# PE and ScalarE expert path: which PSUM banks the token gather alternates between, and the PE waits in front of the first gather of each layer

A Trainium2 kernel in raw Bass, reviewed for correctness before it was run.

## The reference

~~~python
import jax, jax.numpy as jnp
from jax import lax
import numpy as np
D_MODEL = 1024
BATCH = 1
SEQ = 256
DEPTH = 2
CHUNK = 64
MEM_LEN = 256
EPS = 1e-6
ROPE_THETA = 10000.0
MIX_WIDTH = D_MODEL // 2
A_HEAD_DIM = 64
A_HEADS = MIX_WIDTH // A_HEAD_DIM
A_KV_HEADS = A_HEADS // 4
A_WINDOW = 128
A_WIN_CHUNKS = A_WINDOW // CHUNK
B_BLOCK = 128
B_GROUPS = 4
B_GROUP_DIM = MIX_WIDTH // B_GROUPS
C_GROUPS = 8
C_CONV = 3
N_BRANCH = 3
X_HEADS = 4
X_HEAD_DIM = D_MODEL // X_HEADS
N_GROUPS = 4
EXPERTS_PER_GROUP = 8
N_EXPERTS = N_GROUPS * EXPERTS_PER_GROUP
TOP_K = 2
EXPERT_FF = D_MODEL // 2
MOE_BLOCK = 128
IN_WIDTHS = (A_HEADS * A_HEAD_DIM, A_KV_HEADS * A_HEAD_DIM, A_KV_HEADS * A_HEAD_DIM,
             MIX_WIDTH, MIX_WIDTH, MIX_WIDTH, MIX_WIDTH, MIX_WIDTH, N_BRANCH * D_MODEL)
IN_TOTAL = (A_HEADS + 2 * A_KV_HEADS) * A_HEAD_DIM + 5 * MIX_WIDTH + N_BRANCH * D_MODEL
kernel_name = 'hybrid_chunk_causal_swa_gmlp_shortconv_hmoe'
def rms_norm(x, g):
    xf = x.astype(jnp.float32)
    y = xf * lax.rsqrt(jnp.mean(xf * xf, axis=-1, keepdims=True) + EPS)
    return (y * g.astype(jnp.float32)).astype(x.dtype)
def split_columns(p):
    outs = []
    start = 0
    for w in IN_WIDTHS:
        outs.append(p[..., start:start + w])
        start += w
    return outs
def apply_rope(t, positions):
    half = t.shape[-1] // 2
    inv = ROPE_THETA ** (-jnp.arange(half, dtype=jnp.float32) / half)
    ang = positions.astype(jnp.float32)[..., None] * inv
    cos = jnp.cos(ang)[:, :, None, :]
    sin = jnp.sin(ang)[:, :, None, :]
    tf = t.astype(jnp.float32)
    t1, t2 = tf[..., :half], tf[..., half:]
    return jnp.concatenate([t1 * cos - t2 * sin, t2 * cos + t1 * sin], axis=-1).astype(t.dtype)
def sliding_window_gqa(q, k, v, sinks):
    bsz, seq = q.shape[0], q.shape[1]
    nc = seq // CHUNK
    grp = A_HEADS // A_KV_HEADS
    kw = A_WIN_CHUNKS * CHUNK
    qc = q.reshape(bsz, nc, CHUNK, A_KV_HEADS, grp, A_HEAD_DIM)
    lead = (A_WIN_CHUNKS - 1) * CHUNK
    pad = ((0, 0), (lead, 0), (0, 0), (0, 0))
    kp = jnp.pad(k, pad).reshape(bsz, nc + A_WIN_CHUNKS - 1, CHUNK, A_KV_HEADS, A_HEAD_DIM)
    vp = jnp.pad(v, pad).reshape(bsz, nc + A_WIN_CHUNKS - 1, CHUNK, A_KV_HEADS, A_HEAD_DIM)
    kb = jnp.concatenate([kp[:, j:j + nc] for j in range(A_WIN_CHUNKS)], axis=2)
    vb = jnp.concatenate([vp[:, j:j + nc] for j in range(A_WIN_CHUNKS)], axis=2)
    key_chunk = jnp.arange(nc)[:, None] - (A_WIN_CHUNKS - 1) + jnp.arange(kw)[None, :] // CHUNK
    valid = key_chunk >= 0
    s = jnp.einsum('bcqhgd,bckhd->bchgqk', qc, kb).astype(jnp.float32) * (A_HEAD_DIM ** -0.5)
    s = jnp.where(valid[None, :, None, None, None, :], s, -1e30)
    sink = jnp.broadcast_to(sinks.astype(jnp.float32).reshape(1, 1, A_KV_HEADS, grp, 1, 1),
                            s.shape[:-1] + (1,))
    p = jax.nn.softmax(jnp.concatenate([s, sink], axis=-1), axis=-1)[..., :kw]
    o = jnp.einsum('bchgqk,bckhd->bcqhgd', p.astype(v.dtype), vb)
    return o.reshape(bsz, seq, A_HEADS * A_HEAD_DIM)
def spatial_gating(u, v, ln_g, ln_b, w_s, b_s):
    bsz, seq = u.shape[0], u.shape[1]
    nb = seq // B_BLOCK
    vg = v.reshape(bsz, seq, B_GROUPS, B_GROUP_DIM).astype(jnp.float32)
    mu = jnp.mean(vg, axis=-1, keepdims=True)
    var = jnp.mean(jnp.square(vg - mu), axis=-1, keepdims=True)
    vn = ((vg - mu) * lax.rsqrt(var + EPS) * ln_g.astype(jnp.float32).reshape(B_GROUPS, B_GROUP_DIM)
          + ln_b.astype(jnp.float32).reshape(B_GROUPS, B_GROUP_DIM))
    vn = vn.astype(u.dtype).reshape(bsz, nb, B_BLOCK, B_GROUPS, B_GROUP_DIM)
    pos_chunk = jnp.arange(B_BLOCK) // CHUNK
    mask = (pos_chunk[:, None] >= pos_chunk[None, :]).astype(w_s.dtype)
    mixed = jnp.einsum('gij,bnjgc->bnigc', w_s * mask, vn) + b_s.T[None, None, :, :, None]
    return u * mixed.reshape(bsz, seq, MIX_WIDTH)
def short_conv(cx, cb, cc, conv_w):
    z = cc * cx
    y = lax.conv_general_dilated(z, conv_w[:, None, :].astype(z.dtype), window_strides=(1,),
                                 padding=[(C_CONV - 1, 0)],
                                 dimension_numbers=('NWC', 'WIO', 'NWC'),
                                 feature_group_count=MIX_WIDTH)
    return cb * y
def memory_cross_attention(h, m, w_q, w_kv, w_o):
    bsz, seq = h.shape[0], h.shape[1]
    q = (h @ w_q).reshape(bsz, seq, X_HEADS, X_HEAD_DIM)
    kv = (m @ w_kv).reshape(bsz, m.shape[1], 2, X_HEADS, X_HEAD_DIM)
    k, v = kv[:, :, 0], kv[:, :, 1]
    s = jnp.einsum('bshd,bmhd->bhsm', q, k).astype(jnp.float32) * (X_HEAD_DIM ** -0.5)
    p = jax.nn.softmax(s, axis=-1).astype(v.dtype)
    o = jnp.einsum('bhsm,bmhd->bshd', p, v).reshape(bsz, seq, D_MODEL)
    return o @ w_o
def hierarchical_moe(h, w_rg, b_rg, w_re, b_re, w_e1, w_e2):
    bsz, seq, dm = h.shape
    n_tok = bsz * seq
    xt = h.reshape(n_tok, dm)
    pg = jax.nn.softmax((xt @ w_rg + b_rg).astype(jnp.float32), axis=-1)
    gv, gi = lax.top_k(pg, 1)
    g_w, g_idx = gv[:, 0], gi[:, 0]
    le = (xt @ w_re + b_re).astype(jnp.float32).reshape(n_tok, N_GROUPS, EXPERTS_PER_GROUP)
    le_sel = le[jnp.arange(n_tok), g_idx]
    tv, tj = lax.top_k(le_sel, TOP_K)
    w_top = jax.nn.softmax(tv, axis=-1) * g_w[:, None]
    e_id = g_idx[:, None] * EXPERTS_PER_GROUP + tj
    n_asg = n_tok * TOP_K
    a_e = e_id.reshape(n_asg).astype(jnp.int32)
    a_w = w_top.reshape(n_asg)
    a_t = jnp.repeat(jnp.arange(n_tok, dtype=jnp.int32), TOP_K)
    order = jnp.argsort(a_e, stable=True)
    s_e, s_t, s_w = a_e[order], a_t[order], a_w[order]
    counts = jnp.bincount(a_e, length=N_EXPERTS).astype(jnp.int32)
    starts = jnp.cumsum(counts) - counts
    padded = (counts + MOE_BLOCK - 1) // MOE_BLOCK * MOE_BLOCK
    pad_ends = jnp.cumsum(padded)
    pad_starts = pad_ends - padded
    dest = pad_starts[s_e] + (jnp.arange(n_asg, dtype=jnp.int32) - starts[s_e])
    n_blk = -(-n_asg // MOE_BLOCK) + N_EXPERTS
    n_slot = n_blk * MOE_BLOCK
    slot_t = jnp.full((n_slot,), n_tok, jnp.int32).at[dest].set(s_t)
    slot_w = jnp.zeros((n_slot,), xt.dtype).at[dest].set(s_w.astype(xt.dtype))
    blk_e = jnp.minimum(jnp.searchsorted(pad_ends, jnp.arange(n_blk, dtype=jnp.int32) * MOE_BLOCK,
                                         side='right'), N_EXPERTS - 1)
    x_pad = jnp.concatenate([xt, jnp.zeros((1, dm), xt.dtype)], axis=0)
    xs = x_pad[slot_t].reshape(n_blk, MOE_BLOCK, dm)
    def expert_block(args):
        xb, e = args
        gu = xb @ w_e1[e]
        return (jax.nn.silu(gu[:, :EXPERT_FF]) * gu[:, EXPERT_FF:]) @ w_e2[e]
    ys = lax.map(expert_block, (xs, blk_e)).reshape(n_slot, dm)
    y = jnp.zeros((n_tok + 1, dm), xt.dtype).at[slot_t].add(ys * slot_w[:, None])[:n_tok]
    return y.reshape(bsz, seq, dm)
def setup_inputs(seed: int = 0) -> dict:
    key = jax.random.key(seed)
    ks = jax.random.split(key, 27)
    L, D = DEPTH, D_MODEL
    def nrm(k, shape, scale):
        return jax.random.normal(k, shape, jnp.float32) * scale
    return {
        'x': nrm(ks[0], (BATCH, SEQ, D), 1.0),
        'mem': nrm(ks[1], (BATCH, MEM_LEN, D), 1.0),
        'positions': jnp.broadcast_to(jnp.arange(SEQ, dtype=jnp.int32), (BATCH, SEQ)),
        'mix_norm': 1.0 + nrm(ks[2], (L, D), 0.05),
        'w_in': nrm(ks[3], (L, D, IN_TOTAL), D ** -0.5),
        'b_gate': nrm(ks[4], (L, N_BRANCH * D), 0.1),
        'attn_sinks': nrm(ks[5], (L, A_HEADS), 0.5),
        'gmlp_ln_g': 1.0 + nrm(ks[6], (L, MIX_WIDTH), 0.05),
        'gmlp_ln_b': nrm(ks[7], (L, MIX_WIDTH), 0.02),
        'gmlp_w_s': nrm(ks[8], (L, B_GROUPS, B_BLOCK, B_BLOCK), B_BLOCK ** -0.5),
        'gmlp_b_s': 1.0 + nrm(ks[9], (L, B_GROUPS, B_BLOCK), 0.1),
        'conv_w': nrm(ks[10], (L, C_CONV, MIX_WIDTH), C_CONV ** -0.5),
        'w_branch': nrm(ks[11], (L, N_BRANCH, MIX_WIDTH, D), MIX_WIDTH ** -0.5),
        'w_out': nrm(ks[12], (L, D, D), D ** -0.5),
        'xattn_norm': 1.0 + nrm(ks[13], (L, D), 0.05),
        'mem_norm': 1.0 + nrm(ks[14], (L, D), 0.05),
        'w_xq': nrm(ks[15], (L, D, D), D ** -0.5),
        'w_xkv': nrm(ks[16], (L, D, 2 * D), D ** -0.5),
        'w_xo': nrm(ks[17], (L, D, D), D ** -0.5),
        'ffn_norm': 1.0 + nrm(ks[18], (L, D), 0.05),
        'w_router_group': nrm(ks[19], (L, D, N_GROUPS), D ** -0.5),
        'b_router_group': nrm(ks[20], (L, N_GROUPS), 0.01),
        'w_router_expert': nrm(ks[21], (L, D, N_EXPERTS), D ** -0.5),
        'b_router_expert': nrm(ks[22], (L, N_EXPERTS), 0.01),
        'w_expert_in': nrm(ks[23], (L, N_EXPERTS, D, 2 * EXPERT_FF), D ** -0.5),
        'w_expert_out': nrm(ks[24], (L, N_EXPERTS, EXPERT_FF, D), EXPERT_FF ** -0.5),
        'final_norm': 1.0 + nrm(ks[25], (D,), 0.05),
    }
def reference(x, mem, positions, mix_norm, w_in, b_gate, attn_sinks, gmlp_ln_g, gmlp_ln_b,
              gmlp_w_s, gmlp_b_s, conv_w, w_branch, w_out, xattn_norm, mem_norm, w_xq, w_xkv,
              w_xo, ffn_norm, w_router_group, b_router_group, w_router_expert, b_router_expert,
              w_expert_in, w_expert_out, final_norm):
    bsz, seq = x.shape[0], x.shape[1]
    for l in range(DEPTH):
        h = rms_norm(x, mix_norm[l])
        q, k, v, u, vg, cx, cb, cc, gl = split_columns(h @ w_in[l])
        q = apply_rope(q.reshape(bsz, seq, A_HEADS, A_HEAD_DIM), positions)
        k = apply_rope(k.reshape(bsz, seq, A_KV_HEADS, A_HEAD_DIM), positions)
        v = v.reshape(bsz, seq, A_KV_HEADS, A_HEAD_DIM)
        y_a = sliding_window_gqa(q, k, v, attn_sinks[l])
        y_b = spatial_gating(jax.nn.gelu(u), jax.nn.gelu(vg), gmlp_ln_g[l], gmlp_ln_b[l],
                             gmlp_w_s[l], gmlp_b_s[l])
        y_c = short_conv(cx, cb, cc, conv_w[l])
        gates = jax.nn.sigmoid((gl + b_gate[l]).astype(jnp.float32)).astype(x.dtype)
        gates = gates.reshape(bsz, seq, N_BRANCH, D_MODEL)
        merged = (gates[:, :, 0] * (y_a @ w_branch[l, 0])
                  + gates[:, :, 1] * (y_b @ w_branch[l, 1])
                  + gates[:, :, 2] * (y_c @ w_branch[l, 2]))
        x = x + merged @ w_out[l]
        x = x + memory_cross_attention(rms_norm(x, xattn_norm[l]), rms_norm(mem, mem_norm[l]),
                                       w_xq[l], w_xkv[l], w_xo[l])
        x = x + hierarchical_moe(rms_norm(x, ffn_norm[l]), w_router_group[l], b_router_group[l],
                                 w_router_expert[l], b_router_expert[l],
                                 w_expert_in[l], w_expert_out[l])
    return rms_norm(x, final_norm)
_drawn_inputs = setup_inputs
def setup_inputs(seed=0):
    import zlib
    import numpy as np
    out = dict(_drawn_inputs(seed))
    spreads = {}
    factors = {'attn_sinks': 8.0,
     'xattn_norm': 3.108,
     'mem_norm': 3.115,
     'b_router_expert': 2.929,
     'b_router_group': 3.493}
    for name, (base, spread) in spreads.items():
        noise = np.random.default_rng([zlib.crc32(name.encode()), seed]).standard_normal(out[name].shape)
        drawn = base * np.exp(spread * noise) if base else spread * noise
        out[name] = __import__('jax').numpy.asarray(drawn.astype(out[name].dtype))
    for name, factor in factors.items():
        out[name] = (out[name] * factor).astype(out[name].dtype)
    return out
~~~

## The kernel before

This version deadlocked:

~~~text
DeadlockException: Deadlock detected!
simulate(): machine quiescent with 19 timeline(s) still parked — deadlock:
  core 0 I-145: parked on SemWait { wait: SyncWait { sync_type: semaphore, id: 118, ant_name: Some("units_used"), wait_mode: sem_ge_imm, wait_value: Some(1), wait_reg: None }, receive_overhead_ns: 0 }
  core 0 I-15303: parked on SemWait { wait: SyncWait { sync_type: semaphore, id: 96, ant_name: Some("barrier_Pool_Activation_PE_DVE_SP_gather"), wait_mode: sem_ge_imm, wait_value: Some(4), wait_reg: None }, receive_overhead_ns: 8 }
  core 0 I-1713: parked on SemWait { wait: SyncWait { sync_type: semaphore, id: 211, ant_name: Some("gathered_main"), wait_mode: sem_ge_imm, wait_value: Some(1), wait_reg: None }, receive_overhead_ns: 8 }
  core 0 I-1715: parked on DeviceAcquire { device: Engine { engine: Activation, component: WAIT_STAGE }, role: OTHER, parts: DeviceParts { mask: 65535, mode: 0 } }
  core 0 I-1717: parked on DeviceAcquire { device: Engine { engine: Activation, component: WAIT_STAGE }, role: OTHER, parts: DeviceParts { mask: 65535, mode: 0 } }
  core 0 I-1719: parked on DeviceAcquire { device: Engine { engine: Activation, component: WAIT_STAGE }, role: OTHER, parts: DeviceParts { mask: 65535, mode: 0 } }
  core 0 I-1721: parked on DeviceAcquire { device: Engine { engine: Activation, component: WAIT_STAGE }, role: OTHER, parts: DeviceParts { mask: 65535, mode: 0 } }
[cut]
~~~

Parts that the change does not touch are left out, as marked.

~~~python
from contextlib import ExitStack
import numpy as np
import concourse.bass as bass
from concourse import mybir
F32 = mybir.dt.float32
F32R = mybir.dt.float32r
I32 = mybir.dt.int32
ALU = mybir.AluOpType
ACT = mybir.ActivationFunctionType
AX = mybir.AxisListType
P = 128
D = 1024
T = 256
L = 2
KC = D // P
TB = T // P
MW = 512
MC = MW // P
NE = 32
NG = 4
EPG = NE // NG
SL = 32
XB = (2 * T) // SL - 1
EPS = 1e-6
NEG = -1e30
R = 6
UNIT = 4096
SPARE = (3, 3)
EI = 8
TURNS = NE // EI
ROW_MIX, ROW_GATE, ROW_CONV, ROW_XN, ROW_MN, ROW_FF, ROW_FIN = 0, 8, 32, 44, 52, 60, 68
ROWS = 76
C_ID, C_TRI, C_ROT, C_SWAP, C_RSW, C_INV, C_IOTA, C_IDX, C_THR, C_END = 0, 128, 256, 384, 512, 640, 641, 898, 899, 906
KV_UNITS = ["xk0", "xk1", "xv0", "xv1"]
MIX_UNITS = (["q", "kv", "u", "vg", "cx", "cb", "cc"]
# ... lines 36 to 49 left out
UNIT_NO, FIRST_EXPERT, PIECES = plan_units()
PIECE_NO = {key: n for n, key in enumerate(PIECES)}
HI = 3
MIX_JOBS = ([("q", 2), ("k", 1), ("v", 1), ("u", 2), ("rot", 4), ("vg", 2), ("ws", 1), ("s", 4),
# ... lines 54 to 57 left out
KV_JOBS = [("xk", 4), ("xv", 4)]
KV_LOAD_BEHIND = (15, 36, 54, 72)
KV_CAST_IN = (7, 13, 19, 25)
KV_PIECE_IN = (8, 9, 14, 15, 20, 21, 26, 27)
def plan_jobs():
# ... lines 63 to 65 left out
    for layer in range(L):
        order += jobs(layer, ([("norm0", 1)] if layer else []) + MIX_JOBS)
        order += jobs(layer, [("moe", 4), ("place", 1), ("count", 1), ("start", 1), ("table", 1)])
        order += jobs(layer + 1, KV_JOBS) if layer + 1 < L else []
    order += jobs(L, [("norm0", 1), ("out", 4)])
    bank_of = {"xo": (0, 1, 4, 0), "htok": (5, 7, 2, 3), "router": 6, "moe": None, "place": 4, "count": 6, "start": 6, "table": 6}
    plan, used, at, held = {}, [0] * 8, 0, 0
    for key in order:
        early = key[0] > 0 and key[1] in ("xk", "xv")
        bank = 6 if early else bank_of.get(key[1], at % 8)
        if isinstance(bank, tuple):
            bank = bank[key[2]]
        if bank is None:
            bank, held = key[2], 4
        elif key[1] == "norm0":
            held = 0
        if key[1] not in bank_of and bank < held:
            bank = held
        plan[key] = [bank, 0, used[bank]]
        used[bank] += 1
        at = bank + 1
    ended = []
    for n, key in enumerate(order):
        if key[1] == "norm0" and key[0] > 0:
            ended += [(key[0] - 1, "moe", i) for i in range(4)]
        if key[1] != "moe":
# ... lines 92 to 95 left out
JOB = plan_jobs()
def jobs_before(layer, name, bank):
    keys = list(JOB)
    return sum(JOB[key][0] == bank for key in keys[:keys.index((layer, name, 0))])
def piece_job(layer, unit, half):
    if unit == "kv":
# ... lines 102 to 105 left out
def trunk(nc, A, out):
    with ExitStack() as ctx:
        def sb(name, shape, dt=F32):
            return ctx.enter_context(nc.sbuf_tensor(name, shape, dt))
        def sem(name):
            return ctx.enter_context(nc.semaphore(name))
# ... lines 112 to 116 left out
        AW = 10640
# ... lines 118 to 123 left out
        psum = ctx.enter_context(nc.psum_tensor("banks", [P, 8, 512], F32))
# ... lines 125 to 145 left out
        mhat_dram = nc.dram_tensor("mhat", (P, KC * T), F32).ap()
        kv_dram = nc.dram_tensor("kv", (L, 2, P, KC * T), F32).ap()
# ... lines 148 to 218 left out
        xprobT = region(8576, TB, 4, T)
        xTe = region(2048, KC, EI * SL)
        swt = region(4480, EI, T)
        selw = region(6528, TB, EI, 4 * SL)
        logit = region(8576, TB, NG + NE)
        rt = region(8660, 22, NE)
        place = region(9370, TB, NE)
        wtok = region(9434, TB, NE)
        mask = region(9498, TB, NE)
# ... lines 228 to 230 left out
        hhT = region(9882, P)
        sel = over("sel", arena_at, 10016, TB, EI, SL)
        ysb = stat[:, 0:T]
        slot_loaded = [sem(f"slot_loaded{i}") for i in range(R)]
# ... lines 235 to 241 left out
        def unit_at(layer, r):
            return r if r < R else r + SPARE[layer]
        bank_free = [sem(f"bank_free{i}") for i in range(8)]
        S = {n: sem(n) for n in (
            "acc_ready", "units_used", "act_step", "dve_step", "pool_step", "x_loaded", "mem_loaded", "cst_loaded", "small_loaded", "rows_loaded",
# ... lines 247 to 250 left out
            "mem_squared", "mem_rooted", "mem_diag_ready", "mem_rstd_ready", "mhat_ready", "mhat_stored", "mhat_loaded", "m_high", "m_ready", "next_kv_loaded", "stage_stored0", "stage_stored1",
            "qx_ready", "xs_shifted", "xs_exped", "xprob_ready", "xprobT_ready", "o_high", "o_ready", "htok_high", "htok_ready", "gff_loaded", "wr_scaled", "ssq_ready", "ssq_biased", "rms_ready", "rstd_ready", "r_shift",
            "r_exp", "mask_ready", "extra_ready", "span_ready", "table_ready", "out_ready", "stored", "zero_ready", "eps_ready",
            "w_high", "w_split")}
# ... lines 255 to 260 left out
        def piece_view(tensor, layer, unit, half):
            kc = MC if unit.startswith("br") else KC
            n = 256 if unit == "kv" else 512
            if layer and unit in KV_UNITS:
                flat = (spare_lo if tensor is w_lo else spare_unit)[:, 0:kc * n]
            else:
                flat = tensor[:, UNIT_NO[layer, unit] % R, 0:kc * n]
            return flat.rearrange("p (k n) -> p k n", k=kc)[:, :, half * 256:half * 256 + 256]
        def high_view(layer, unit, half):
            kc = MC if unit.startswith("br") else KC
            buffer = half if layer and unit in KV_UNITS else PIECE_NO[layer, unit, half] % HI
            return w_hi[:, buffer, 0:kc * 256].rearrange("p (k n) -> p k n", k=kc)
        def ahead_of(layer, unit, half, ahead):
# ... lines 274 to 276 left out
        def job_begin(pe, layer, name, i=0):
            bank, _, before = JOB[layer, name, i]
            if before:
                pe.wait_ge(bank_free[bank], before)
            return psum[:, bank, :]
        def job_wait(eng, layer, name, i=0):
            bank, ready, _ = JOB[layer, name, i]
            eng.wait_ge(S["acc_ready"], ready)
            return psum[:, bank, :]
        def free(layer, name, i=0):
            return bank_free[JOB[layer, name, i][0]]
        block = ctx.enter_context(nc.Block())
        @block.sync
        def _(sp):
# ... lines 291 to 330 left out
            for layer in range(L):
# ... lines 332 to 340 left out
                w2 = A["w_expert_out"][layer].rearrange("e (p k) n -> e p (k n)", p=P)
                def expert_unit(place, e, x, loaded):
                    src = w1[bass.ds(e, 1), x] if x < 2 else w2[bass.ds(e, 1)]
                    sp.dma_start(place, src.squeeze(0)).then_inc(loaded, 16)
                def ring_unit(n):
                    u, slot = expert_place(layer, n)
# ... lines 347 to 351 left out
                for n in range(R):
                    ring_unit(n)
                    if n == R - 1 and SPARE[layer] > 1:
                        sp.wait_ge(S["acc_ready"], piece_job(layer, "xo1", 1)[1])
                        spare_load(1)
# ... lines 357 to 382 left out
                X = extra_sems[layer]
# ... lines 384 to 409 left out
        def _(act):
# ... lines 411 to 419 left out
            def split_to(layer, unit, half, ahead=2):
                while split[0] <= ahead_of(layer, unit, half, ahead):
                    n = split[0]
                    key = PIECES[n]
                    early = lambda piece: piece[0] > 0 and piece[1] in KV_UNITS
                    if early(key):
                        j = KV_UNITS.index(key[1])
# ... lines 427 to 485 left out
            def memory_high(layer, memory, high):
                for k in range(KC):
                    post(act.activation(high[:, k, :], memory(k), ACT.Copy,
                                        scale=vec[:, layer, ROW_MN + k:ROW_MN + k + 1]), "m_high")
            def v_part(i):
                acc = two(job_wait(act, 0, "xv", i))
                for tb in range(TB):
                    post(act.activation(v_made[:, tb, i * 256:i * 256 + 256], acc[:, tb, :], ACT.Copy,
                                        scale=mem_rstd_tok[:, tb:tb + 1]), "kv_made")
                act.sem_inc(free(0, "xv", i), 1)
# ... lines 496 to 537 left out
            for layer in range(L):
# ... lines 539 to 647 left out
                        exps(1)
                    evac(layer, "xq", i, qxT[:, 2 * i:2 * i + 2, :], "qx_ready")
                    if i == 1:
                        split_to(layer, "xq0", 1)
                turned(0)
                turned(1)
                exps(2)
                exps(3)
                for i in range(4):
                    if i == 2:
                        turned(2)
                        turned(3)
                    acc = job_wait(act, layer, "xpv", i)
                    post(act.copy(h_hi[:, 2 * i:2 * i + 2, :], two(acc)), "o_high")
                for i in range(4):
                    split_to(layer, f"xo{i // 2}", i % 2)
                link(act.activation(small[:, 58:59], small[:, 95:96], ACT.Sqrt))
                token_roots(layer)
                act.wait_ge(S["rstd_ready"], layer + 1)
                for j in range(4):
                    half, tb = j // 2, j % 2
                    acc = job_wait(act, layer, "htok", j)
                    post(act.activation(htok_hi[:, tb, half * 512:half * 512 + 512].rearrange("t (k p) -> t k p", k=4),
                                        acc.rearrange("t (p k) -> t k p", k=4), ACT.Copy, scale=rstd_tok[:, tb:tb + 1]), "htok_high")
                def router_exps():
                    act.wait_ge(S["r_shift"], layer + 1)
                    link(act.activation(rt[:, 20, 0:8], rt[:, 20, 0:8], ACT.Exp))
                    post(act.activation(rt[:, 21, 0:2], rt[:, 21, 0:2], ACT.Exp), "r_exp")
                    link(act.activation(small[:, 58:59], small[:, 95:96], ACT.Silu))
                router_exps()
                def next_kv(n):
                    if n == KV_CAST_IN[0] - 1:
                        act.wait_ge(S["mhat_loaded"], 16)
                        act.wait_ge(S["units_used"], 3 * NE * layer + R + 3)
                        memory_high(layer + 1, lambda k: next_mhat[:, k, :], next_hi)
                    if n in KV_CAST_IN:
                        split_to(layer + 1, KV_UNITS[KV_CAST_IN.index(n)], 1, ahead=0)
                    if n in KV_PIECE_IN:
                        i = KV_PIECE_IN.index(n)
                        kind, i = i // 4, i % 4
                        stage = lnt[:, i % 2, :]
                        stored = S[f"stage_stored{i % 2}"]
                        if kind or i >= 2:
                            act.wait_ge(stored, 16 * (2 * kind + i // 2))
                        evac(layer + 1, ("xk", "xv")[kind], i, two(stage), "kv_made")
                        if kind == 0:
                            act.dma_start(kv_dram[layer + 1, 0][:, i * 512:(i + 1) * 512], stage).then_inc(stored, 16)
                        else:
                            act.dma_start(kv_dram[layer + 1, 1].rearrange("p (t d) -> p t d", t=TB)[:, :, i * 256:(i + 1) * 256],
                                          two(stage)).then_inc(stored, 16)
                act.wait_ge(S["gff_loaded"], 32)
                def experts(Q, turn, ne, after=lambda e: None):
                    n0 = turn * ne
                    for k in range(KC):
                        act.wait_ge(Q["gathered"], turn * 4 + (k // 2 + 1))
                        act.activation(xTe[:, k, 0:ne * SL], psum[:, (7, 5)[k // 2 % 2], k % 2 * T:k % 2 * T + ne * SL], ACT.Copy,
                                       scale=gff[:, layer, k:k + 1]).then_inc(Q["xe_ready"], 1)
                    for e in range(ne):
                        act.wait_ge(Q["gu_ready"], n0 + (e + 1))
                        act.activation(sg, psum[:, 4, (e % 2) * T:(e % 2) * T + P], ACT.Silu).then_inc(Q["silu_ready"], 1)
                        act.wait_ge(Q["swt_turned"], n0 + (e + 1))
                        act.copy(swt[:, e, :], psum[:, 7, 0:T]).then_inc(Q["swt_ready"], 1)
                        after(e)
                base = layer * TURNS
                if layer + 1 < L:
                    for turn in range(TURNS):
                        experts(main_sems, base + turn, EI, lambda e: next_kv(turn * EI + e))
                else:
                    experts(main_sems, base, EI)
                    with act.Fori(base + 1, base + TURNS) as turn:
                        experts(main_sems, turn, EI)
                act.wait_ge(S["table_ready"], layer + 1)
                count = act.value_load(tabi[0:1, 32:33], min_val=0, max_val=XB)
                with act.If(count > 0):
                    with act.Fori(0, count) as k:
                        experts(extra_sems[layer], k, 1)
            x_norm(L, "norm0", False)
            for i in range(4):
                evac(L, "out", i, arena[:, i * 512:(i + 1) * 512], "out_ready", view=lambda a: a)
        @block.vector
        def _(dve):
            steps = [0]
            def link(ins):
                steps[0] += 1
                ins.then_inc(S["dve_step"], 1)
                dve.wait_ge(S["dve_step"], steps[0])
            def post(ins, stage):
                link(ins)
                dve.sem_inc(S[stage], 1)
            split = [0]
            def split_to(layer, unit, half, ahead=2):
                while split[0] <= ahead_of(layer, unit, half, ahead):
                    key = PIECES[split[0]]
                    dve.wait_ge(S["w_high"], split[0] + 1)
                    post(dve.tensor_tensor(piece_view(w_lo, *key), piece_view(ring, *key), high_view(*key).bitcast(F32),
                                           ALU.subtract), "w_split")
                    split[0] += 1
            def bc(v, n):
                return v.unsqueeze(2).broadcast_to([P, v.shape[1], n])
            two = lambda acc: acc.rearrange("p (c t) -> p c t", c=2)
            flat = lambda v: v.rearrange("p a b -> p (a b)")
            post(dve.memset(zero[:, :], 0.0), "zero_ready")
            post(dve.memset(small[:, 95:96], EPS), "eps_ready")
            n_norm, n_high, n_x, n_sum = [0], [0], [4], [0]
            def pair_sums(*pairs):
                for i in pairs:
                    n_sum[0] += 1
                    dve.wait_ge(S["sq_ready"], n_sum[0])
                    post(dve.tensor_tensor(hT[:, 2 * i, :], hT[:, 2 * i, :], hT[:, 2 * i + 1, :], ALU.add), "sum_ready")
            def norm(col, layer, split_low):
                dve.wait_ge(S["std_ready"], n_norm[0] + 1)
                n_norm[0] += 1
                link(dve.reciprocal(rstd, std))
                for i in range(5):
                    for k in (2 * i, 2 * i + 1) if i < 4 else ():
                        ins = dve.scalar_tensor_tensor(hT[:, k, :], xT[:, k, :], vec[:, layer, col + k:col + k + 1], rstd,
                                                       ALU.mult, ALU.mult)
                        if k % 2:
                            post(ins, "h_full")
                    if split_low and i:
                        n_high[0] += 1
                        dve.wait_ge(S["h_high"], n_high[0])
# ... lines 770 to 832 left out
            for layer in range(L):
# ... lines 834 to 1055 left out
                def token_low(j):
                    half, tb = j // 2, j % 2
                    part = lambda v: v[:, tb, half * 512:half * 512 + 512].rearrange("t (k p) -> t k p", k=4)
                    dve.wait_ge(S["htok_high"], 4 * layer + j + 1)
                    acc = job_wait(dve, layer, "htok", j)
                    post(dve.scalar_tensor_tensor(part(htok_lo), acc.rearrange("t (p k) -> t k p", k=4), rstd_tok[:, tb:tb + 1],
# ... lines 1062 to 1066 left out
                def next_kv(n):
                    if n == KV_CAST_IN[0] - 1:
                        memory_low(layer + 1, lambda k: next_mhat[:, k, :], next_hi, next_lo)
                    if n in KV_CAST_IN:
                        split_to(layer + 1, KV_UNITS[KV_CAST_IN.index(n)], 1, ahead=0)
                acc = job_wait(dve, layer, "place")
                pl = acc[:, 0:TB * NE].rearrange("p (t n) -> p t n", t=TB)
                dve.wait_ge(S["mask_ready"], layer + 1)
                link(dve.scalar_tensor_tensor(place[:, :, :], pl, 1.0, mask[:, :, :], ALU.add, ALU.mult))
                dve.sem_inc(free(layer, "place"), 1)
                def experts(Q, turn, ne, build, after=lambda e: None):
                    n0 = turn * ne
                    dve.wait_ge(Q["sel_used"], turn + 1)
                    build()
                    for e in range(ne):
                        dve.wait_ge(Q["silu_ready"], n0 + (e + 1))
                        dve.tensor_tensor(hh, sg, psum[:, 4, (e % 2) * T + P:(e % 2) * T + T], ALU.mult).then_inc(Q["hid_ready"], 1)
                        dve.wait_ge(Q["hid_ready"], n0 + (e + 1))
                        dve.transpose(hhT.rearrange("p (k s) -> p k s", k=4),
                                      hh.rearrange("p (r k) -> p k r", k=4)).then_inc(Q["hidT_ready"], 1)
                        dve.wait_ge(Q["y_done"], n0 + (e + 1))
                        dve.tensor_copy(ysb, psum[:, 5, 0:T]).then_inc(Q["y_copied"], 1)
                        after(e)
                base = layer * TURNS
# ... lines 1091 to 1107 left out
                def main_turn(turn, before=lambda: None, between=lambda: None, after=lambda e: None):
                    def build():
                        Q = main_sems
                        io = iota[:, 1:SL + 1].unsqueeze(1).broadcast_to([P, EI, SL])
                        at = (turn - base) * EI
                        for tb in range(TB):
                            dve.tensor_tensor(sel[:, tb], bc(place[:, tb, bass.ds(at, EI)], SL), io,
                                              ALU.is_equal).then_inc(Q["sel_ready"], 1)
                        before()
                        for tb in range(TB):
                            dve.wait_ge(Q["sel_ready"], turn * 4 + (tb * 2 + tb + 2 - tb * 2))
                            four = selw[:, tb].rearrange("p e (j s) -> p e j s", j=4)
                            w = wtok[:, tb, bass.ds(at, EI)].unsqueeze(2).unsqueeze(3).broadcast_to([P, EI, 4, SL])
                            dve.tensor_tensor(four, w, sel[:, tb].bitcast(F32).unsqueeze(2).broadcast_to([P, EI, 4, SL]),
                                              ALU.mult).then_inc(Q["sel_ready"], 1)
                        between()
# ... lines 1124 to 1158 left out
                with dve.If(count > 0):
                    with dve.Fori(0, count) as k:
                        e = dve.value_load(tabi[0:1, bass.ds(k, 1)], min_val=0, max_val=NE - 1)
                        b = dve.value_load(tabi[0:1, bass.ds(k + 16, 1)], min_val=0, max_val=7)
                        def build():
                            Q = extra_sems[layer]
                            for tb in range(TB):
                                dve.tensor_tensor(sel[:, tb, 0, :], place[:, tb, bass.ds(e, 1)].broadcast_to([P, SL]),
                                                  iota[:, bass.ds(b * SL + 1, SL)], ALU.is_equal).then_inc(Q["sel_ready"], 1)
                            for tb in range(TB):
                                dve.wait_ge(Q["sel_ready"], k * 4 + (tb + 2))
                                four = selw[:, tb, 0, :].rearrange("p (j s) -> p j s", j=4)
                                w = wtok[:, tb, bass.ds(e, 1)].unsqueeze(2).broadcast_to([P, 4, SL])
                                dve.tensor_tensor(four, w, sel[:, tb, 0:1, :].bitcast(F32).broadcast_to([P, 4, SL]), ALU.mult).then_inc(Q["sel_ready"], 1)
                        experts(extra_sems[layer], k, 1, build)
                if layer + 1 < L:
# ... lines 1175 to 1184 left out
        def _(pe):
# ... lines 1186 to 1208 left out
            def three(acc, w, x, kc, stationary, moving, waits=None):
                for k in range(kc):
                    if waits and k % 2 == 0:
                        waits(k // 2)
                    passes = ((0, 0), (0, 1), (1, 0))
                    for n, (a, b) in enumerate(passes):
                        ins = pe.matmul(acc, stationary(a, k), moving(b, k), start=k == 0 and n == 0,
                                        stop=k == kc - 1 and n == 2)
                return ins
            def dense(layer, unit, job, x, kc=KC, i0=0, waits=None, halves=(0, 1)):
                for half in halves:
                    w = piece(layer, unit, half)
                    acc = job_begin(pe, layer, job, i0 + half)
                    for c in range(2):
                        ins = three(acc[:, c * T:(c + 1) * T], w, x, kc, lambda a, k: w[a][:, k, c * P:(c + 1) * P],
                                    lambda b, k: x[b][:, k, :], waits if half == 0 and c == 0 else None)
                    done(ins)
            def dense_by_parts(layer, unit, job, x, waits, i0=0):
                w, acc = {}, {}
                for part, half in ((0, 0), (1, 0), (0, 1), (1, 1), (2, 0), (2, 1), (3, 0), (3, 1)):
# ... lines 1229 to 1233 left out
                    for c in range(2):
                        for k in (2 * part, 2 * part + 1):
                            for n, (a, b) in enumerate(((0, 0), (0, 1), (1, 0))):
                                ins = pe.matmul(acc[half][:, c * T:(c + 1) * T], w[half][a][:, k, c * P:(c + 1) * P], x[b][:, k, :],
                                                start=c == 0 and k == 0 and n == 0, stop=k == KC - 1 and n == 2,
                                                skip_group_check=True)
                    if part == KC // 2 - 1:
# ... lines 1241 to 1273 left out
            for layer in range(L):
# ... lines 1275 to 1406 left out
                            done(ins)
                def route(i):
                    for k in (2 * i, 2 * i + 1):
                        for tb in range(TB):
                            ins = pe.matmul(router_acc[:, tb * (NG + NE):(tb + 1) * (NG + NE)], xT[:, k, tb * P:(tb + 1) * P], wr[:, k, :],
                                            start=k == 0 and tb == 0, stop=k == KC - 1, skip_group_check=True)
                    return ins
                dense(layer, "xo1", "xo", o, i0=2, halves=(0,))
                pe.wait_ge(S["wr_scaled"], layer + 1)
                tok_acc = [job_begin(pe, layer, "htok", j) for j in range(2)]
                router_acc = job_begin(pe, layer, "router")
                x_part(1)
                turn_x(0)
                turn_x(1)
                route(0)
                route(1)
                dense(layer, "xo1", "xo", o, i0=2, halves=(1,))
                tok_acc += [job_begin(pe, layer, "htok", j) for j in range(2, 4)]
                x_part(2)
                turn_x(2)
                route(2)
                x_part(3)
                turn_x(3)
                done(route(3))
                def begin_sums():
                    pe.wait_ge(S["zero_ready"], 1)
                    for j in range(4):
                        acc = job_begin(pe, layer, "moe", j)
                        row = slice(32 * j, 32 * j + 1)
                        pe.matmul(acc[:, 0:2], zero[row, :], iota[row, 0:2], start=True, stop=False, skip_group_check=True,
                                  tile_position=(32 * j, 0))
                def stay_warm(n):
                    pe.wait_ge(bank_free[1], JOB[layer, "moe", 1][2])
                    for _ in range(n):
                        pe.matmul(psum[:, 1, 0:T], ident, iota[:, 0:T], start=True, stop=True)
                stay_warm(11)
                pe.wait_ge(S["mask_ready"], layer + 1)
                acc = job_begin(pe, layer, "place")
                pe.matmul(acc[:, 0:NE], tri, mask[:, 0, :], start=True, stop=True)
                pe.matmul(acc[:, NE:2 * NE], tri, mask[:, 1, :], start=True, stop=False)
                done(pe.matmul(acc[:, NE:2 * NE], ones[:, :], mask[:, 0, :], start=False, stop=True))
                acc = job_begin(pe, layer, "count")[:, T:]
                pe.matmul(acc[0:NE, 64:65], mask[:, 0, :], ones[:, 0:1], start=True, stop=False)
                done(pe.matmul(acc[0:NE, 64:65], mask[:, 1, :], ones[:, 0:1], start=False, stop=True))
                stay_warm(3)
                def starts():
                    pe.wait_ge(S["extra_ready"], layer + 1)
                    acc = job_begin(pe, layer, "start")[:, T:]
                    done(pe.matmul(acc[0:NE, 0:1], tri[0:NE, 0:NE], tab[0:NE, 8:9], start=True, stop=True))
                def tables():
                    pe.wait_ge(S["span_ready"], layer + 1)
                    acc = job_begin(pe, layer, "table")[:, T:]
                    pe.matmul(acc[0:1, 0:16], ones[0:NE, 0:1], tab[0:NE, 32:48], start=True, stop=True)
                    pe.matmul(acc[0:1, 16:32], ones[0:NE, 0:1], tab[0:NE, 16:32], start=True, stop=True)
                    done(pe.matmul(acc[0:1, 32:33], ones[0:NE, 0:1], tab[0:NE, 8:9], start=True, stop=True))
                for bank in (5, 6, 7):
                    pe.wait_ge(bank_free[bank], jobs_before(layer, "place", bank))
                def next_kv(n):
                    if n in KV_PIECE_IN:
                        i = KV_PIECE_IN.index(n)
                        pe.wait_ge(S["m_ready"], KC * (layer + 2))
                        if i < 4:
                            dense(layer + 1, f"xk{i // 2}", "xk", (next_hi, next_lo), i0=i - i % 2, halves=(i % 2,))
                        else:
                            dense_tokens(layer + 1, f"xv{i // 2 - 2}", "xv", (next_hi, next_lo), i0=i - i % 2 - 4, halves=(i % 2,))
                def experts(Q, turn, ne, slot_wait, slot_done, unit, small_jobs=(), between=lambda e: None):
                    n0 = turn * ne
                    pe.wait_ge(Q["sel_ready"], turn * 4 + 2)
                    def first_product(e, chunks):
                        G = psum[:, 4, (e % 2) * T:(e % 2) * T + T]
                        for k in chunks:
                            if k % 4 == 0:
                                slot_wait(e, k // 4)
                            w = unit(e, k // 4).rearrange("p (k a b) -> p k a b", k=4, a=2)
                            for j in range(4):
                                ins = pe.matmul(G[32 * j:32 * j + 32, :], xTe[:, k, e * SL:(e + 1) * SL],
                                                w[:, k % 4, :, j * P:(j + 1) * P], start=k == 0, stop=k == KC - 1,
                                                tile_position=(0, 32 * j))
                            if k == 3:
                                slot_done(ins)
                        return ins
                    for r in range(4):
                        if small_jobs and r % 2 == 0:
                            pe.wait_ge(S["htok_ready"], 4 * layer + r + 1)
                        if r >= 2:
                            pe.wait_ge(Q["xe_ready"], turn * 8 + 2 * (r - 1))
                        for k in (2 * r, 2 * r + 1):
                            acc = psum[:, (7, 5)[r % 2], k % 2 * T:k % 2 * T + ne * SL]
                            for part in (htok_hi, htok_lo):
                                for tb in range(TB):
                                    if small_jobs and k % 4 == 0 and part is htok_lo and tb == 1:
                                        pe.wait_ge(S["htok_ready"], 4 * layer + r + 2)
                                    ins = pe.matmul(acc, part[:, tb, k * P:(k + 1) * P], sel[:, tb, 0:ne, :].rearrange("p e s -> p (e s)"),
                                                    start=tb == 0 and part is htok_hi, stop=tb == 1 and part is htok_lo)
                        ins.then_inc(Q["gathered"], 1)
                        if r and small_jobs:
                            pe.wait_ge(Q["xe_ready"], turn * 8 + 2 * r)
                            first_product(0, (2 * r - 2, 2 * r - 1))
                    pe.wait_ge(Q["xe_ready"], turn * 8 + 8)
                    if small_jobs:
                        begin_sums()
                    for e in range(ne):
                        ins = first_product(e, (6, 7) if small_jobs and e == 0 else range(KC))
                        ins.then_inc(Q["gu_ready"], 1)
                        if e < len(small_jobs):
                            small_jobs[e]()
                        if e == 0:
                            pe.wait_ge(Q["sel_ready"], turn * 4 + 4)
                        if ne > 1 and e:
                            pe.wait_ge(Q["swt_ready"], n0 + e)
                        for tb in range(TB):
                            ins = pe.transpose(psum[:, 7, tb * P:(tb + 1) * P], selw[:, tb, e, :], ident)
                        ins.then_inc(Q["swt_turned"], 1)
                        between(e)
                        pe.wait_ge(Q["hidT_ready"], n0 + (e + 1))
                        slot_wait(e, 2)
                        w = unit(e, 2).rearrange("p (k n) -> p k n", k=4)
                        for k in range(4):
                            for j in range(4):
                                ins = pe.matmul(psum[32 * j:32 * j + 32, 5, 0:T], hhT[:, k * SL:(k + 1) * SL],
                                                w[:, k, j * T:(j + 1) * T], start=k == 0, stop=k == 3, tile_position=(0, 32 * j))
                                if k == 0 and j == 0:
                                    slot_done(ins)
                                if e == ne - 1 and k == 1 and j == 0:
                                    ins.then_inc(Q["sel_used"], 1)
                        ins.then_inc(Q["y_done"], 1)
                        pe.wait_ge(Q["y_copied"], n0 + (e + 1))
                        pe.wait_ge(Q["swt_ready"], n0 + (e + 1))
                        for c in range(2):
                            for j in range(4):
                                ins = pe.matmul(psum[:, j, c * T:(c + 1) * T], ysb[32 * j:32 * j + 32, c * P:(c + 1) * P],
                                                swt[32 * j:32 * j + 32, e, :], start=False, stop=False,
                                                skip_group_check=True, tile_position=(32 * j, 0))
                                if c == 0 and j == 0:
                                    slot_done(ins)
                    return ins
                base = layer * TURNS
                pe.drain().then_inc(main_sems["sel_used"], 1) if layer == 0 else None
                u0 = FIRST_EXPERT[layer]
                def unit(e, x, first):
                    u, slot = expert_place(layer, 3 * e + x + (0 if first else 3 * EI))
                    return ring[:, slot, :] if u is not None else spare_units[slot]
                def unit_done(ins):
                    ins.then_inc(S["units_used"], 1)
                def main_turn(turn, small_jobs=(), between=lambda e: None):
                    first = bool(small_jobs)
                    def slot_wait(e, x):
                        per = 3 * EI // R
# ... lines 1555 to 1559 left out
                        else:
                            pe.wait_ge(slot_loaded[slot], turn * (16 * per) + 16 * (u // R + 1 - (base + 1) * per))
                    experts(main_sems, turn, EI, slot_wait, unit_done, lambda e, x: unit(e, x, first), small_jobs, between)
                if layer + 1 < L:
                    main_turn(base, (starts, tables), next_kv)
# ... lines 1565 to 1570 left out
                X = extra_sems[layer]
# ... lines 1572 to 1584 left out
                for j in range(4):
                    row = slice(32 * j, 32 * j + 1)
                    done(pe.matmul(psum[:, j, 0:2], zero[row, :], iota[row, 0:2], start=False, stop=True, skip_group_check=True,
                                   tile_position=(32 * j, 0)))
            norm(L, "norm0")
# ... lines 1590 to 1595 left out
_INS = ['x', 'mem', 'positions', 'mix_norm', 'w_in', 'b_gate', 'attn_sinks', 'gmlp_ln_g', 'gmlp_ln_b',
# ... lines 1597 to 1599 left out
def constants():
# ... lines 1601 to 1612 left out
    c[:, C_IDX] = p
    c[:, C_THR:C_THR + 7] = SL * np.arange(1, 8)
    return c
def kernel(**inputs):
# ... lines 1617 to 1620 left out
    for name in _INS:
        a = np.ascontiguousarray(inputs[name])
        arrays[f"in_{name}"] = a
        aps[name] = nc.dram_tensor(f"in_{name}", a.shape, mybir.dt.from_np(a.dtype), kind="ExternalInput").ap()
    arrays["in_cst"] = constants()
    aps["cst"] = nc.dram_tensor("in_cst", (P, C_END), F32, kind="ExternalInput").ap()
    out = nc.dram_tensor("out", (1, T, D), F32, kind="ExternalOutput").ap()
# ... lines 1628 to 1631 left out
~~~

## The change

The first gather of a layer should start as soon as the first token tile is split, while VectorE is still splitting the later ones. PE therefore holds only for bank 5 before it releases `sel`, and waits for bank 7 only when the second gather group needs it. The gather order becomes 5, 7, 5, 7 on both PE and ScalarE. A wait on `htok_high` now covers the second token block's high half, which the early bank 7 wait used to cover.

~~~diff
--- before.py
+++ after.py
@@ -699,9 +699,9 @@
                 def experts(Q, turn, ne, after=lambda e: None):
                     n0 = turn * ne
                     for k in range(KC):
                         act.wait_ge(Q["gathered"], turn * 4 + (k // 2 + 1))
-                        act.activation(xTe[:, k, 0:ne * SL], psum[:, (7, 5)[k // 2 % 2], k % 2 * T:k % 2 * T + ne * SL], ACT.Copy,
+                        act.activation(xTe[:, k, 0:ne * SL], psum[:, (5, 7)[k // 2 % 2], k % 2 * T:k % 2 * T + ne * SL], ACT.Copy,
                                        scale=gff[:, layer, k:k + 1]).then_inc(Q["xe_ready"], 1)
                     for e in range(ne):
                         act.wait_ge(Q["gu_ready"], n0 + (e + 1))
                         act.activation(sg, psum[:, 4, (e % 2) * T:(e % 2) * T + P], ACT.Silu).then_inc(Q["silu_ready"], 1)
@@ -1458,10 +1458,9 @@
                     acc = job_begin(pe, layer, "table")[:, T:]
                     pe.matmul(acc[0:1, 0:16], ones[0:NE, 0:1], tab[0:NE, 32:48], start=True, stop=True)
                     pe.matmul(acc[0:1, 16:32], ones[0:NE, 0:1], tab[0:NE, 16:32], start=True, stop=True)
                     done(pe.matmul(acc[0:1, 32:33], ones[0:NE, 0:1], tab[0:NE, 8:9], start=True, stop=True))
-                for bank in (5, 6, 7):
-                    pe.wait_ge(bank_free[bank], jobs_before(layer, "place", bank))
+                pe.wait_ge(bank_free[5], jobs_before(layer, "place", 5))
                 def next_kv(n):
                     if n in KV_PIECE_IN:
                         i = KV_PIECE_IN.index(n)
                         pe.wait_ge(S["m_ready"], KC * (layer + 2))
@@ -1487,12 +1486,15 @@
                         return ins
                     for r in range(4):
                         if small_jobs and r % 2 == 0:
                             pe.wait_ge(S["htok_ready"], 4 * layer + r + 1)
+                            pe.wait_ge(S["htok_high"], 4 * layer + r + 2)
+                        if small_jobs and r == 1:
+                            pe.wait_ge(bank_free[7], jobs_before(layer, "place", 7))
                         if r >= 2:
                             pe.wait_ge(Q["xe_ready"], turn * 8 + 2 * (r - 1))
                         for k in (2 * r, 2 * r + 1):
-                            acc = psum[:, (7, 5)[r % 2], k % 2 * T:k % 2 * T + ne * SL]
+                            acc = psum[:, (5, 7)[r % 2], k % 2 * T:k % 2 * T + ne * SL]
                             for part in (htok_hi, htok_lo):
                                 for tb in range(TB):
                                     if small_jobs and k % 4 == 0 and part is htok_lo and tb == 1:
                                         pe.wait_ge(S["htok_ready"], 4 * layer + r + 2)
~~~

## The check

The check is the build for the chip, then a run in the instruction-level simulator with its race detector on. The run must end, and the outputs must be finite and agree with the reference within bounds. The ways it can end:

A. it passes
B. a data race: two accesses to the same memory (SBUF, PSUM or DRAM) that nothing orders, a PSUM bank conflict among them
C. a semaphore race: a wait that different increments can meet, or an increment or clear that is not ordered with a wait and can change what the wait sees
D. deadlock or hang: instructions wait on each other for ever, whether the build finds the cycle, the simulator stops, or the run times out
E. NaN or inf turns up in an output or on the way
F. wrong values: finite, but they differ from the reference by more than the check allows
G. a read of memory that was never written or still holds another tile's data, or an access out of bounds
H. the build refuses the kernel: no space, an operand or instruction that the hardware rules do not allow, or a check of the builder such as low-precision accumulation
I. the chip stops the program with an error

## The review, before the run

**The old stall.** ScalarE was parked on `gathered_main >= 1` and SP on `units_used >= 1`, so PE never finished gather group 0 of layer 0. The old loop waited on banks 5, 6 and 7 before `pe.drain().then_inc(main_sems["sel_used"], 1)`. VectorE's `experts` begins with `dve.wait_ge(Q["sel_used"], turn + 1)` and only then runs `build()`, with its `before()` hook. If `token_low(1)` runs in that hook, bank 7 cannot be freed until PE has drained, and PE cannot drain until bank 7 is free. Layer 1 has no such cycle: layer 0 leaves `sel_used` at 1 + 4 = 5, and turn 4 needs 5.

**New order in layer 0.** PE waits only for bank 5, meaning htok 0 through `token_low(0)`, and then drains. VectorE builds `sel`, which brings `sel_ready` to 2. PE passes `htok_ready >= 1` and `htok_high >= 2` and runs k=0 up to the low half of tb 1, where it needs `htok_ready >= 2`. `token_low(1)` can now run, because it needs only ScalarE's cast and a finished PE job. The cycle is broken if `token_low(0)` runs before `build()`. Its call site is in omitted lines, so this place deserves the least trust.

**Bank 6 wait dropped.** It is redundant. `job_begin(pe, layer, "count")` already waits for every earlier bank 6 job, the router included. The later bank 6 jobs have their own `job_begin`.

**Bank 7.** htok 1 lives there (`"htok": (5, 7, 2, 3)`). Group 0 now writes bank 5, so VectorE may still read bank 7. The new `r == 1` wait on `bank_free[7]` precedes the first gather write to bank 7. The Trainium skill's PSUM page forbids two engines in one bank and quadrant at once; here they are in different banks.

**Gather reuse within a turn.**
- r=2 rewrites bank 5 after `xe_ready >= turn*8+2`, when chunks 0 and 1 have been evacuated.
- r=3 rewrites bank 7 after +4.
- The transposes into bank 7 and the y product into bank 5 come after +8.
- ScalarE uses the same `(5, 7)[k // 2 % 2]`, so both sides agree for every k.

**Across turns and the extra loop.** The next r=0 writes bank 5, whose last reader is the `ysb` copy. The next r=1 writes bank 7, whose last reader is the `swt` copy. PE waits for `y_copied` and `swt_ready` of each expert before its last products, so either bank order is safe.

**htok operands.**
- Group 0 reads `htok_hi` for both tb; `htok_high >= 4*layer+2` covers j=0 and j=1.
- Group 2 needs 4*layer+4, which covers j=2 and j=3.
- The low halves wait for r+1, then r+2, at k=0 and k=4. Chunks 1 to 3 and 5 to 7 follow in PE order.
- `token_low(2)` and `token_low(3)` write columns 512 and up, disjoint from groups 0 and 1.

**Place and sums.** Bank 4 is written by `first_product` only after `sel_ready`, and VectorE reads `place` before building `sel`. `begin_sums` still waits through `job_begin` for banks 0 to 3, so the late splits of htok 2 and 3 are covered.

**Semaphores.** `htok_high` has a single writer, ScalarE, in order. `bank_free[7]` is awaited at the full count of earlier jobs, and each of those jobs waited for the frees before it. The new waits sit under `small_jobs`, in the visible unrolled first turn; the dynamic turns need none of them.

**Numerics.** The same products run in the same order per accumulator. Each k group finishes before its neighbour's `start` clears the bank's bits, and that clear leaves the finished data alone.

What remains is a hidden call site that still closes a cycle, or an arena overlap that the stall had masked.

A 75%, B 8%, C 2%, D 9%, E 1%, F 3%, G 1%, H 1%, I 0%
Forecast: A

## The result

The version passed the check. It also gave the right result on a Trainium2 chip.

## Why

The earlier run fixes where the stop lay. An instruction waits for `gathered_main` to reach 1, with Activation's wait stage blocked behind it. With `turn * 4 + (k // 2 + 1)`, the value 1 means turn 0 with k = 0 or 1. PE had therefore not finished gather group 0 of layer 0.

**Which wait went away.** The change removes only the early PE waits on banks 6 and 7; the other edits rename banks or add waits. In the printed code the bank 6 wait repeats an earlier one. `job_begin(pe, layer, "count")` uses bank 6 and waits for the same earlier jobs, and PE had passed it already. That leaves bank 7.

**The likely cycle, in code order.**
- PE used to wait for `bank_free[7]` first, and only after that ran `pe.drain().then_inc(main_sems["sel_used"], 1)`.
- VectorE waits for `sel_used` at `turn + 1`, and only after that calls `build()` with its `before()` hook.
- If `token_low(1)`, which reads bank 7, is called from that hook, PE waits for a free that VectorE issues only after PE's drain.

No printed log line is identified as PE's or VectorE's, and the call site is left out. The holder is therefore inferred.

**Bank 7.** The late wait is safe because group 0 no longer writes that bank. `(5, 7)[r % 2]` sends group 0 to bank 5, whose frees PE still awaits in front. Group 1 writes bank 7 after `pe.wait_ge(bank_free[7], jobs_before(layer, "place", 7))`. With the old order `(7, 5)` and the late wait, group 0 could write bank 7 while htok 1 was still being read (not run).

**Why the late wait does not bring the stop back.** Group 0 already waits for `htok_ready` at `4 * layer + 2` before its low product for `tb == 1`. By r = 1 the second low half has been posted, and only its bank release can remain. The order of that post and release lies partly in lines left out.

**Both engines changed together.** ScalarE reads `(5, 7)[k // 2 % 2]`, which equals PE's choice for k = 2r and 2r + 1. Swapping one side only would make ScalarE read the other group's bank (not run).

**High halves.** In group 0 the `htok_hi` product for tb = 1 comes before the wait on the second low half, and `htok_ready >= 4 * layer + 1` covers j = 0 only. The new `pe.wait_ge(S["htok_high"], 4 * layer + r + 2)` gives `4 * layer + 2` at r = 0 and orders the read after ScalarE's second cast. Without it the read would have no visible order, now that the early bank 7 wait is gone (not run).

At r = 2 the value is `4 * layer + 4`. There it is mostly a second guard, since `xe_ready` already follows all four casts in ScalarE's program. The run ended, so neither value closes a cycle; those casts stand before ScalarE's first `gathered` wait of the layer.

**Reuse.** Group 2 rewrites bank 5 after `xe_ready` reaches 2 in the turn, and group 3 rewrites bank 7 after 4. The transposes and y products follow 8. Between turns, PE has waited for `y_copied` and `swt_ready` of the last expert, so bank 5 and bank 7 are both drained and either order works.

**Layer 1.** `sel_used` starts with the drain's 1 and gains 1 for each of four turns, so it is 5 when VectorE asks for 4 + 1.

The evidence does not separate the parts of the change. No run shows the wait removal without the bank swap or without the `htok_high` wait.

## On a chip

The check's race detector counts an unordered PSUM bank conflict as a data race, but a simulator pass is not by itself a measurement at real timing; the Trainium skill's page "PSUM — Partial Sum Buffer" says that near the edge of the overlap window colliding reads can return wrong data without the error being raised. Here the version also gave the right result on a Trainium2 chip, and nothing shown says how many chip runs that was.

## The review in hindsight

The forecast of A was right. The deciding step was tying the old stall to the order of PE's bank waits and its drain: "PE cannot drain until bank 7 is free". The review then checked that the moved wait still precedes the first write to bank 7, and that `htok_high` replaces the cover for the high halves. Its main doubt, the call site of the low splits, concerned lines left out.

Two small points remain. "SP on `units_used >= 1`" names an engine that the log does not name for that instruction. The review also did not say whether the new bank 7 wait could itself stop PE; the visible code narrows that: group 0 already waits for `htok_ready` at 2 for `tb == 1`, so by r = 1 the second low half is posted and only its release can be missing.

## What to carry to other kernels

When a wait is moved later to break a deadlock, list everything the old wait covered: the bank's next writer, and also any operand whose readiness it implied. Give each its own wait before its first use, as `bank_free[7]` at r = 1 and `htok_high` at r = 0 do here. If the banks swap roles, change the producer and the consumer together and recheck reuse within a turn and across turns. Then confirm that each new wait's producer can run without anything that the waiting engine issues after that wait.
